# A change to a kernel

A Trainium2 kernel in Tile. Each change is traced through the code before it is run; then its result is given, and at the end why.

## The inputs

From the reference program:

~~~python
D_MODEL = 1024
BATCH = 1
SEQ = 256
DEPTH = 2
N_A_LAYERS = DEPTH // 2
N_B_LAYERS = DEPTH - N_A_LAYERS
DN_HEADS = 8
DN_HEAD_K = 128
DN_HEAD_V = 128
DN_CONV = 4
DN_CHUNK = 64
DN_KEY_WIDTH = DN_HEADS * DN_HEAD_K
DN_VAL_WIDTH = DN_HEADS * DN_HEAD_V
DN_QKV_WIDTH = 2 * DN_KEY_WIDTH + DN_VAL_WIDTH
DN_IN_WIDTH = DN_QKV_WIDTH + DN_VAL_WIDTH + 2 * DN_HEADS
NSA_HEADS = 16
NSA_KV_GROUPS = 4
NSA_HEAD_DIM = 64
NSA_REP = NSA_HEADS // NSA_KV_GROUPS
NSA_WIDTH = NSA_HEADS * NSA_HEAD_DIM
N_BRANCH = 3
CMP_BLOCK = 32
CMP_STRIDE = 16
CMP_HIDDEN = 128
SEL_BLOCK = 64
SEL_TOPK = 16
WINDOW = 512
Q_BLOCK = 128
FORCED_SCORE = 1.0e4
NSA_IN_WIDTH = NSA_WIDTH + N_BRANCH * NSA_WIDTH + N_BRANCH * NSA_HEADS
SHARED_KV_WIDTH = N_BRANCH * 2 * NSA_KV_GROUPS * NSA_HEAD_DIM
ROPE_THETA = 10000.0
NORM_EPS = 1e-6
DEEPNORM_ALPHA = (2.0 * DEPTH) ** 0.25
DEEPNORM_BETA = (8.0 * DEPTH) ** -0.25
kernel_name = 'yoco_gdn_nsa_deepnorm_hybrid'
~~~

The reference program's inputs, by name, type and shape:

~~~text
x: float32 [1, 256, 1024]
a_w_in: float32 [1, 1024, 4112]
a_conv_w: float32 [1, 4, 3072]
a_a_log: float32 [1, 8]
a_dt_bias: float32 [1, 8]
a_norm_w: float32 [1, 128]
a_w_out: float32 [1, 1024, 1024]
a_ln_w: float32 [1, 1024]
a_ln_b: float32 [1, 1024]
s_w_kv: float32 [1024, 1536]
s_pe_k: float32 [32, 64]
s_pe_v: float32 [32, 64]
s_w1_k: float32 [32, 64, 128]
s_w2_k: float32 [128, 64]
s_w1_v: float32 [32, 64, 128]
s_w2_v: float32 [128, 64]
b_w_in: float32 [1, 1024, 4144]
b_w_out: float32 [1, 1024, 1024]
b_ln_w: float32 [1, 1024]
b_ln_b: float32 [1, 1024]
~~~

## The kernel

This version passes the check below.

~~~python
import math
from contextlib import ExitStack
import numpy as np
import concourse.bass as bass
import concourse.tile as tile
from concourse import mybir
from concourse._compat import with_exitstack
F32 = mybir.dt.float32
F32R = mybir.dt.float32r
BF16 = mybir.dt.bfloat16
AF = mybir.ActivationFunctionType
ALU = mybir.AluOpType
AX = mybir.AxisListType
PSUM = bass.MemoryType.PSUM
P = 128
T = 256
D = 1024
NH = 8
SQRT2 = float((2.0 * 2) ** 0.25)
EPS = 1e-6
UNIT = 129 * 128
NRAW, NSPL, AHEAD, NPOOL, NWARM = 3, 8, 3, 320, 10
NEG = -1e30
C_ID, C_TRI, C_SUF, C_M16, C_BLK, NCON_A = 0, 128, 256, 384, 512, 520
C_CM0, C_CM1, C_ROW, C_BD, C_ROPE, C_KC, NCON_B = 0, 272, 544, 548, 552, 1064, 1192
def make_consts():
    c = np.zeros((P, NCON_A), np.float32)
    p = np.arange(P)[:, None]
    f = np.arange(P)[None, :]
    c[:, C_ID:C_ID + P] = p == f
    c[:, C_TRI:C_TRI + P] = p <= f
    c[:, C_SUF:C_SUF + P] = p > f
    c[:, C_M16:C_M16 + P] = (p // 32 == f // 32) & (p % 32 < 16) & (f % 32 >= 16)
    c[:, C_BLK:C_BLK + 8] = p // 16 == np.arange(8)[None, :]
    ca = c
    c = np.zeros((P, NCON_B), np.float32)
    cm = np.where(f <= p, np.float32(0), np.float32(NEG))
    n = np.arange(16)[None, :]
    for off, t in ((C_CM0, p), (C_CM1, p + P)):
        c[:, off:off + P] = cm
        c[:, off + P:off + 2 * P] = cm
        c[:, off + 256:off + 272] = np.where((n < 15) & (16 * n + 31 <= t), np.float32(0), np.float32(NEG))
    c[:, C_ROW:C_ROW + 1] = p >= 31
    c[:32, C_BD:C_BD + 2] = p[:32] // 16 == np.arange(2)[None, :]
    half = 32
    inv = (10000.0 ** (-np.arange(half, dtype=np.float64) / half)).astype(np.float32)
    def tab(pos):
        ang = pos.astype(np.float32)[:, None] * inv[None, :]
        co, si = np.cos(ang).astype(np.float32), np.sin(ang).astype(np.float32)
        return np.concatenate([co, co], 1), np.concatenate([-si, si], 1)
    for t in range(2):
        co, si = tab(np.arange(P) + t * P)
        s = np.float32(64 ** -0.5)
        for i, a in enumerate((co * s, si * s, co, si)):
            o = C_ROPE + (t * 4 + i) * 64
            c[:, o:o + 64] = a
    co, si = tab(np.minimum(np.arange(16) * 16 + 31, 255))
    for i, a in enumerate((co, si)):
        a = np.concatenate([a.T, a.T], 0)
        c[:, C_KC + i * 64:C_KC + (i + 1) * 64] = np.tile(a, (1, 4))
    return ca, c
@with_exitstack
def trunk(ctx: ExitStack, tc: tile.TileContext, I: dict, out: bass.AP, dbg=None):
    nc = tc.nc
    V, S, G, PE = nc.vector, nc.scalar, nc.gpsimd, nc.tensor
    cp = ctx.enter_context(tc.tile_pool(name="cp", bufs=1))
    ring = ctx.enter_context(tc.tile_pool(name="ring", bufs=4))
    xp_ = ctx.enter_context(tc.tile_pool(name="xp", bufs=1))
    sm = ctx.enter_context(tc.tile_pool(name="sm", bufs=2))
    dr = ctx.enter_context(tc.tile_pool(name="dr", bufs=1, space=bass.MemoryType.DRAM))
    pj = ctx.enter_context(tc.tile_pool(name="pj", bufs=2, space=PSUM))
    ph = ExitStack()
    pg = ph.enter_context(tc.tile_pool(name="pg", bufs=6, space=PSUM))
    b8 = ph.enter_context(tc.tile_pool(name="b8", bufs=8))
    b4 = ph.enter_context(tc.tile_pool(name="b4", bufs=3))
    wk = ph.enter_context(tc.tile_pool(name="wk", bufs=3))
    def big(name, shape, dt=F32):
        return b8.tile(shape, dt, tag="b8", name=name)
    def xtile(tag, name, dt=F32R, shape=(P, 8, T)):
        return xp_.tile(list(shape), dt, tag=tag, name=name)
    def bank(name):
        return pg.tile([P, 512], F32, tag="pg", name=name)
    def pjb(name):
        return pj.tile([P, 512], F32, tag="pj", name=name)
    def dump(name, ap):
        if dbg is not None and name in dbg:
            nc.sync.dma_start(dbg[name], ap)
    order = ([("wqkv", i) for i in range(24)] + [("wz", i) for i in range(8)] +
             [("wo", i) for i in range(8)] + [("skv", i) for i in range(4, 12)] +
             [("skv", i) for i in range(0, 4)] + [("bq", i) for i in range(4)] +
             [("w1", i) for i in range(4)] + [("bq", i) for i in range(4, 8)] +
             [("bz", i) for i in range(24)] + [("bo", i) for i in range(8)])
    index = {k: i for i, k in enumerate(order)}
    raws, splits = {}, {}
    state = {"l": 0, "s": 0}
    def load_to(n):
        while state["l"] < min(n, len(order)):
            k = order[state["l"]]
            t = ring.tile([P, 1024], F32, tag="raw", name=f"raw_{k[0]}_{k[1]}", bufs=NRAW)
            nc.sync.dma_start(t, I[k[0]][k[1]])
            raws[k] = t
            state["l"] += 1
    def split_to(n):
        while state["s"] < min(n, len(order)):
            load_to(state["s"] + NRAW)
            k = order[state["s"]]
            state["s"] += 1
            if k[0] == "w1":
                continue
            r = raws[k]
            h = ring.tile([P, 1024], F32R, tag="whi", name=f"hi_{k[0]}_{k[1]}", bufs=NSPL)
            l = ring.tile([P, 1024], F32R, tag="wlo", name=f"lo_{k[0]}_{k[1]}", bufs=NSPL)
            S.copy(h, r)
            for e, c in ((G, slice(0, NPOOL)), (V, slice(NPOOL, 1024))):
                e.tensor_tensor(l[:, c], r[:, c], h[:, c].bitcast(F32), op=ALU.subtract)
            splits[k] = (h, l)
    def get(k):
        split_to(index[k] + AHEAD)
        return raws[k] if k[0] == "w1" else splits[k]
    def fm_part(ps, k, half, ah, al_):
        wh, wl = get(k)
        wh = wh.rearrange("p (k f) -> p k f", k=8)
        wl = wl.rearrange("p (k f) -> p k f", k=8)
        for kt in range(4 * half, 4 * half + 4):
            PE.matmul(ps[:, 0:T], wh[:, kt, :], ah[:, kt, :], start=kt == 0, stop=False)
            PE.matmul(ps[:, 0:T], wh[:, kt, :], al_[:, kt, :], start=False, stop=False)
            PE.matmul(ps[:, 0:T], wl[:, kt, :], ah[:, kt, :], start=False, stop=kt == 7)
    def proj_fm(k, ah, al_, name):
        ps = pjb(name)
        for half in range(2):
            fm_part(ps, k, half, ah, al_)
        return ps
    def tm_part(ps, k, part, t, ah, al_):
        wh, wl = get(k)
        wh = wh.rearrange("p (k f) -> p k f", k=2)
        wl = wl.rearrange("p (k f) -> p k f", k=2)
        tt = slice(t * P, (t + 1) * P)
        for k4 in range(2):
            kt = part * 2 + k4
            PE.matmul(ps, ah[:, kt, tt], wh[:, k4, :], start=kt == 0, stop=False)
            PE.matmul(ps, al_[:, kt, tt], wh[:, k4, :], start=False, stop=False)
            PE.matmul(ps, ah[:, kt, tt], wl[:, k4, :], start=False, stop=kt == 7)
    fills = []
    def fill(n):
        for _ in range(n):
            if fills:
                fills.pop(0)()
    def add_tm(w, c, ts_, ah, al_, done):
        pst = {}
        def unit(part, t):
            if part == 0:
                pst[t] = pjb(f"p{w}{c}{t}")
            tm_part(pst[t], (w, 4 * c + part), part, t, ah, al_)
            if part == 3:
                done(c, t, pst[t])
        for part in range(4):
            for t in ts_:
                fills.append(lambda part=part, t=t: unit(part, t))
    xT = big("xT", [P, 8, T])
    wba = cp.tile([P, 8, 16], F32, name="wba")
    nc.scalar.dma_start(wba, I["wba"])
    for q in range(4):
        nc.sync.dma_start(xT[:, 2 * q:2 * q + 2, :], I["xT"][:, 2 * q:2 * q + 2, :])
    load_to(1)
    al = cp.tile([P, 2, NH], F32, name="al")
    nc.scalar.dma_start(al, I["al"].partition_broadcast(P))
    con = cp.tile([P, NCON_A], F32, name="con")
    nc.gpsimd.dma_start(con, I["ca"])
    cw = cp.tile([P, 24, 4], F32, name="cw")
    nc.gpsimd.dma_start(cw, I["cw"])
    load_to(2)
    nw = cp.tile([P, 1], F32, name="nw")
    nc.gpsimd.dma_start(nw, I["nw"])
    ident = con[:, C_ID:C_ID + P]
    tri = con[:, C_TRI:C_TRI + P]
    ones = cp.tile([P, 1], F32, name="ones")
    V.memset(ones, 1.0)
    mhalf = cp.tile([P, 16], F32, name="mhalf")
    G.memset(mhalf, -0.5)
    phalf = cp.tile([P, 16], F32, name="phalf")
    G.memset(phalf, 0.5)
    xh = xtile("xh", "xh")
    xl = xtile("xl", "xl")
    for q in range(4):
        c = slice(2 * q, 2 * q + 2)
        S.copy(xh[:, c, :], xT[:, c, :])
        V.tensor_tensor(xl[:, c, :], xT[:, c, :], xh[:, c, :].bitcast(F32), op=ALU.subtract)
    gps = bank("gps")
    warm = wk.tile([P, 512], BF16, tag="w1", name="warm", bufs=6)
    V.memset(warm, 0.0)
    wps = pjb("warm")
    for _ in range(NWARM):
        PE.matmul(wps, warm[:, 0:P], warm, start=True, stop=True)
    for kt in range(8):
        PE.matmul(gps[0:16, T:2 * T], wba[:, kt, :], xT[:, kt, :], start=kt == 0, stop=kt == 7)
    split_to(2)
    ba = wk.tile([16, T], F32, tag="w1", name="ba", bufs=6)
    V.tensor_copy(ba, gps[0:16, T:2 * T])
    for t in range(2):
        PE.transpose(gps[:, t * 16:(t + 1) * 16], ba[:, t * P:(t + 1) * P], ident[0:16, 0:16])
    lg = gps[:, 0:32].rearrange("p (t a h) -> p t a h", t=2, a=2)
    ea = cp.tile([P, NH], F32, name="ea")
    S.activation(ea, al[:, 0, :], AF.Exp)
    beta = cp.tile([P, 2, NH], F32, name="beta")
    S.activation(beta, lg[:, :, 0, :], AF.Exp, scale=-1.0)
    V.tensor_scalar_add(beta, beta, 1.0)
    V.reciprocal(beta, beta)
    s_ = cp.tile([P, 2, NH], F32, name="s_")
    V.tensor_tensor(s_, lg[:, :, 1, :], al[:, 1:2, :].to_broadcast([P, 2, NH]), op=ALU.add)
    na = cp.tile([P, 2, NH], F32, name="na")
    V.tensor_scalar(na, s_, -1.0, None, op0=ALU.mult)
    V.tensor_tensor(na, na, s_, op=ALU.min)
    e_ = cp.tile([P, 2, NH], F32, name="e_")
    S.activation(e_, na, AF.Exp)
    y_ = cp.tile([P, 2, NH], F32, name="y_")
    V.tensor_scalar_add(y_, e_, 2.0)
    V.reciprocal(y_, y_)
    V.tensor_tensor(y_, y_, e_, op=ALU.mult)
    y2 = cp.tile([P, 2, NH], F32, name="y2")
    V.tensor_tensor(y2, y_, y_, op=ALU.mult)
    po = cp.tile([P, 2, NH], F32, name="po")
    V.tensor_scalar(po, y2, 1.0 / 17.0, None, op0=ALU.mult)
    for k in (15, 13, 11, 9, 7, 5, 3):
        V.scalar_tensor_tensor(po, po, 1.0 / k, y2, op0=ALU.add, op1=ALU.mult)
    V.scalar_tensor_tensor(po, po, 1.0, y_, op0=ALU.add, op1=ALU.mult)
    V.tensor_scalar(s_, s_, 0.0, None, op0=ALU.max)
    V.scalar_tensor_tensor(po, po, 2.0, s_, op0=ALU.mult, op1=ALU.add)
    g = cp.tile([P, 2, NH], F32, name="g")
    for t in range(2):
        V.scalar_tensor_tensor(g[:, t, :], po[:, t, :], -1.0, ea, op0=ALU.mult, op1=ALU.mult)
    dump("g", g)
    dump("beta", beta)
    cps = bank("cps")
    gc = cp.tile([P, 24], F32, name="gc")
    def decay():
        PE.matmul(cps[:, 0:16], tri, g.rearrange("p t h -> p (t h)"), start=True, stop=True)
        PE.matmul(cps[:, 16:24], con[:, C_SUF:C_SUF + P], g[:, 0, :], start=True, stop=True)
        V.tensor_copy(gc, cps[:, 0:24])
        for q in range(2):
            hs = slice(4 * q, 4 * q + 4)
            rows = [bank(f"gr{q}{t}") for t in range(2)]
            for t in range(2):
                for h in range(4):
                    PE.matmul(rows[t][:, h * P:(h + 1) * P], g[:, t, 4 * q + h:4 * q + h + 1].to_broadcast([P, P]),
                              tri, start=True, stop=True)
            for h in range(4):
                hh = 4 * q + h
                r0, r1 = rows[0][:, h * P:(h + 1) * P], rows[1][:, h * P:(h + 1) * P]
                V.tensor_scalar(E1[:, hh, 0:P], r0, gc[:, hh:hh + 1], 0.0, op0=ALU.subtract, op1=ALU.min)
                V.tensor_scalar(E1[:, hh, P:T], r1, gc[:, 16 + hh:17 + hh], 0.0, op0=ALU.add, op1=ALU.min)
                V.tensor_scalar(E2[:, hh, :], r1, gc[:, 8 + hh:9 + hh], 0.0, op0=ALU.subtract, op1=ALU.min)
            S.activation(E1[:, hs, :], E1[:, hs, :], AF.Exp)
            S.activation(E2[:, hs, :], E2[:, hs, :], AF.Exp)
            trib = tri[:, None, :].to_broadcast([P, 4, P])
            G.tensor_tensor(E1[:, hs, 0:P], E1[:, hs, 0:P], trib, op=ALU.mult)
            G.tensor_tensor(E2[:, hs, :], E2[:, hs, :], trib, op=ALU.mult)
    E1 = big("E1", [P, NH, T])
    E2 = b4.tile([P, NH, P], F32, tag="b4", name="E2")
    def conv_silu(ps, hd, dst):
        y = wk.tile([P, T], F32, tag="w1", name=f"cv{hd}", bufs=6)
        S.activation(y, ps[:, 0:T], AF.Copy, scale=cw[:, hd, 3:4])
        for i in (2, 1, 0):
            s = 3 - i
            V.scalar_tensor_tensor(y[:, s:], ps[:, 0:T - s], cw[:, hd, i:i + 1], y[:, s:],
                                   op0=ALU.mult, op1=ALU.add)
        S.activation(dst, y, AF.Silu)
    kf = big("kf", [P, NH, T])
    MT1 = big("MT1", [P, NH, T])
    MT2 = b4.tile([P, NH, P], F32, tag="b4", name="MT2")
    AT1, AT2 = E1, E2
    ssk = cp.tile([P, NH, 2], F32, name="ssk")
    sb = cp.tile([P, NH, 2], F32, name="sb")
    nk = cp.tile([P, NH, 2], F32, name="nk")
    scrM = dr.tile([2 * NH * UNIT], F32, name="scrM")
    scrX = dr.tile([2, P, 256], F32, name="scrX")
    def diag_ap(t):
        return bass.AP(tensor=t.tensor, offset=t.offset, ap=[[16 * 128 + 16, 128], [128, 16], [1, 16]])
    def post_k(h):
        kk = bank(f"kk{h}")
        PE.matmul(kk[:, 0:T], kf[:, h, 0:P], kf[:, h, :], start=True, stop=True)
        PE.matmul(kk[:, T:T + P], kf[:, h, P:T], kf[:, h, P:T], start=True, stop=True)
        for t in range(2):
            dg = wk.tile([P, P], F32, tag="w1", name=f"dg{h}{t}", bufs=6)
            V.tensor_tensor_reduce(out=dg, in0=kk[:, t * T:t * T + P], in1=ident, scale=1.0, scalar=0.0,
                                   op0=ALU.mult, op1=ALU.add, accum_out=ssk[:, h, t:t + 1])
        V.tensor_scalar_add(ssk[:, h, :], ssk[:, h, :], EPS)
        G.tensor_tensor(nk[:, h, :], ssk[:, h, :], phalf[:, 0:2], op=ALU.pow)
        V.reciprocal(sb[:, h, :], ssk[:, h, :])
        V.tensor_tensor(sb[:, h, :], sb[:, h, :], beta[:, :, h], op=ALU.mult)
        V.scalar_tensor_tensor(MT1[:, h, :], kk[:, 0:T], sb[:, h, 0:1], E1[:, h, :], op0=ALU.mult, op1=ALU.mult)
        V.scalar_tensor_tensor(MT2[:, h, :], kk[:, T:T + P], sb[:, h, 1:2], E2[:, h, :],
                               op0=ALU.mult, op1=ALU.mult)
        if h % 4 == 3:
            for t in range(2):
                src = MT1[:, h - 3:h + 1, 0:P] if t == 0 else MT2[:, h - 3:h + 1, :]
                d = bass.AP(tensor=scrM.tensor, offset=scrM.offset + (t * NH + h - 3) * UNIT,
                            ap=[[128, 128], [UNIT, 4], [1, 128]])
                nc.gpsimd.dma_start(d, src)
    Vt = big("Vt", [P, 2, NH, P])
    vfs = {}
    def post_v(h):
        vt = bank(f"vt{h}")
        for t in range(2):
            PE.transpose(vt[:, t * P:(t + 1) * P], vfs[h][:, t * P:(t + 1) * P], ident)
        for t in range(2):
            S.activation(Vt[:, t, h, :], vt[:, t * P:(t + 1) * P], AF.Copy, scale=nk[:, h, t:t + 1])
    for h in range(NH):
        ps = proj_fm(("wqkv", 2 * h), xh, xl, f"pv{h}")
        if h == 0:
            decay()
        else:
            post_k(h - 1)
        vfs[h] = wk.tile([P, T], F32, tag="w1", name=f"vf{h}", bufs=6)
        conv_silu(ps, 2 * NH + h, vfs[h])
        ps = proj_fm(("wqkv", 2 * h + 1), xh, xl, f"pk{h}")
        if h:
            post_v(h - 1)
        conv_silu(ps, h, kf[:, h, :])
    ya = wk.tile([P, 2, 16, 16], F32, tag="Y", name="ya", bufs=4)
    yb = wk.tile([P, 2, 16, 16], F32, tag="Y", name="yb", bufs=4)
    Bd, Xs, XsT, fs_ = ya[:, 0], ya[:, 1], yb[:, 0], yb[:, 1]
    G.memset(Xs, 0.0)
    for r in range(16):
        G.memset(Xs[:, r, r:r + 1], 1.0)
    Xc = wk.tile([P, 2, 16, 16], F32, tag="Y", name="Xc", bufs=4)
    X = [None, None]
    blk = con[:, C_BLK:C_BLK + 8]
    m16 = con[:, C_M16:C_M16 + P][:, None, :].to_broadcast([P, NH, P])
    Ms, Ys = [None, None], {}
    lo, hi = slice(0, 64), slice(64, 128)
    def inv_substitute():
        nc.gpsimd.dma_start(Bd, diag_ap(scrM))
        for r in range(15):
            n = 15 - r
            tm = fs_
            V.tensor_tensor(tm[:, 0:n, 0:r + 1], Bd[:, r, r + 1:16].unsqueeze(2).to_broadcast([P, n, r + 1]),
                            Xs[:, r:r + 1, 0:r + 1].to_broadcast([P, n, r + 1]), op=ALU.mult)
            V.tensor_tensor(Xs[:, r + 1:16, 0:r + 1], Xs[:, r + 1:16, 0:r + 1], tm[:, 0:n, 0:r + 1],
                            op=ALU.subtract)
        V.tensor_copy(XsT, Xs.rearrange("p a b -> p b a"))
        nc.gpsimd.dma_start(scrX[0], Xs.rearrange("p a b -> p (a b)"))
        nc.gpsimd.dma_start(scrX[1], XsT.rearrange("p a b -> p (a b)"))
        for m in range(2):
            nc.gpsimd.dma_start(Xc[:, m], bass.AP(tensor=scrX.tensor, offset=scrX.offset + m * P * 256,
                                                  ap=[[16, 128], [2048, 16], [1, 16]]))
    def inv_expand(t):
        X[t] = big(f"X{t}", [P, 2, NH, P])
        for m in range(2):
            xo = X[t][:, m].rearrange("p u (b i) -> p u b i", b=8)
            V.tensor_tensor(xo, Xc[:, m, t * 8:(t + 1) * 8, None, :].to_broadcast([P, 8, 8, 16]),
                            blk[:, None, :, None].to_broadcast([P, 8, 8, 16]), op=ALU.mult)
        Ms[t] = b4.tile([P, NH, P], F32, tag="b4", name=f"Ms{t}")
        G.tensor_tensor(Ms[t], MT1[:, :, 0:P] if t == 0 else MT2, m16, op=ALU.mult)
    def inv_y16(t, q):
        yp = bank(f"yp{t}{q}")
        for h in range(4):
            PE.matmul(yp[:, h * P:(h + 1) * P], Ms[t][:, 4 * q + h, :], X[t][:, 0, 4 * q + h, :],
                      start=True, stop=True)
        Ys[t, q] = wk.tile([P, 4, P], F32, tag="Y", name=f"Y{t}{q}", bufs=4)
        S.copy(Ys[t, q].rearrange("p a b -> p (a b)"), yp)
    def inv_x16(t, q):
        Y = Ys[t, q]
        x1p = bank(f"x1p{t}{q}")
        x2p = bank(f"x2p{t}{q}")
        for h in range(4):
            PE.matmul(x1p[:, h * P:(h + 1) * P], X[t][:, 1, 4 * q + h, :], Y[:, h, :], start=True, stop=True)
            PE.matmul(x2p[:, h * P:(h + 1) * P], Y[:, h, :], X[t][:, 1, 4 * q + h, :], start=True, stop=True)
        for m, pp in ((0, x1p), (1, x2p)):
            xx = X[t][:, m, 4 * q:4 * q + 4, :].rearrange("p a b -> p (a b)")
            V.tensor_tensor(xx, xx, pp, op=ALU.subtract)
    def inv_y32(t):
        yp = bank(f"y32{t}")
        for h in range(NH):
            for b in range(2):
                l_, h_ = slice(64 * b, 64 * b + 32), slice(64 * b + 32, 64 * b + 64)
                M_ = MT1[l_, h, h_] if t == 0 else MT2[l_, h, h_]
                PE.matmul(yp[h_, h * 32:(h + 1) * 32], M_, X[t][l_, 0, h, l_], start=True, stop=True)
        Ys[t, 2] = wk.tile([P, NH, 32], F32, tag="Y", name=f"Y32{t}", bufs=4)
        for b in range(2):
            h_ = slice(64 * b + 32, 64 * b + 64)
            S.copy(Ys[t, 2][h_].rearrange("p a b -> p (a b)"), yp[h_, 0:256])
    def inv_x32(t):
        Y = Ys[t, 2]
        xp = bank(f"x32{t}")
        for h in range(NH):
            for b in range(2):
                l_, h_ = slice(64 * b, 64 * b + 32), slice(64 * b + 32, 64 * b + 64)
                PE.matmul(xp[h_, h * 32:(h + 1) * 32], X[t][h_, 1, h, h_], Y[h_, h, :], start=True, stop=True)
                PE.matmul(xp[l_, h * 32:(h + 1) * 32], Y[h_, h, :], X[t][h_, 1, h, h_], start=True, stop=True)
        for b in range(2):
            l_, h_ = slice(64 * b, 64 * b + 32), slice(64 * b + 32, 64 * b + 64)
            S.mul(X[t][h_, 0, :, l_], xp[h_, 0:256].rearrange("p (a b) -> p a b", a=8), -1.0)
            V.tensor_scalar(X[t][l_, 1, :, h_], xp[l_, 0:256].rearrange("p (a b) -> p a b", a=8), -1.0, None,
                            op0=ALU.mult)
    def inv_y64(t):
        yp = bank(f"y64{t}")
        for h in range(NH):
            M_ = MT1[lo, h, hi] if t == 0 else MT2[lo, h, hi]
            PE.matmul(yp[hi, h * 64:(h + 1) * 64], M_, X[t][lo, 0, h, lo], start=True, stop=True)
        Ys[t, 3] = wk.tile([P, NH, 64], F32, tag="Y", name=f"Y64{t}", bufs=4)
        S.copy(Ys[t, 3][hi].rearrange("p a b -> p (a b)"), yp[hi, :])
    def inv_x64(t):
        xp = bank(f"x64{t}")
        for h in range(NH):
            PE.matmul(xp[lo, h * 64:(h + 1) * 64], Ys[t, 3][hi, h, :], X[t][hi, 1, h, hi], start=True, stop=True)
        V.tensor_scalar(X[t][lo, 1, :, hi], xp[lo, :].rearrange("p (a b) -> p a b", a=8), -1.0, None, op0=ALU.mult)
    sqp = cps
    qfs = {}
    def post_q(h):
        qf = qfs[h]
        sq = wk.tile([P, T], F32, tag="w1", name=f"sq{h}", bufs=6)
        S.activation(sq, qf, AF.Square)
        qk = bank(f"qk{h}")
        PE.matmul(qk[:, 0:T], kf[:, h, 0:P], qf, start=True, stop=True)
        PE.matmul(qk[:, T:T + P], kf[:, h, P:T], qf[:, P:T], start=True, stop=True)
        for t in range(2):
            PE.matmul(sqp[:, 32 + t * 8 + h:33 + t * 8 + h], sq[:, t * P:(t + 1) * P], ones, start=True, stop=True)
        V.scalar_tensor_tensor(AT1[:, h, :], qk[:, 0:T], sb[:, h, 0:1], E1[:, h, :], op0=ALU.mult, op1=ALU.mult)
        V.scalar_tensor_tensor(AT2[:, h, :], qk[:, T:T + P], sb[:, h, 1:2], E2[:, h, :],
                               op0=ALU.mult, op1=ALU.mult)
    steps = {2: [lambda: inv_expand(0)], 3: [lambda: inv_expand(1), lambda: inv_y16(0, 0)],
             4: [lambda: inv_y16(0, 1), lambda: inv_x16(0, 0), lambda: inv_y16(1, 0)],
             5: [lambda: inv_x16(0, 1), lambda: inv_y16(1, 1), lambda: inv_x16(1, 0)],
             6: [lambda: inv_y32(0), lambda: inv_x16(1, 1), lambda: inv_x32(0)],
             7: [lambda: inv_y32(1), lambda: inv_y64(0), lambda: inv_x32(1)]}
    for h in range(NH):
        ps = proj_fm(("wqkv", 16 + h), xh, xl, f"pq{h}")
        if h == 0:
            post_k(NH - 1)
            inv_substitute()
        else:
            post_q(h - 1)
        if h == 1:
            post_v(NH - 1)
        qfs[h] = wk.tile([P, T], F32, tag="w1", name=f"qf{h}", bufs=6)
        conv_silu(ps, NH + h, qfs[h])
        for f in steps.get(h, ()):
            f()
    dump("MT1", MT1)
    zs = big("zs", [P, 2, D])
    def z_done(c, t, ps):
        S.activation(zs[:, t, c * 512:(c + 1) * 512], ps, AF.Silu)
    for c in range(2):
        add_tm("wz", c, (0, 1), xh, xl, z_done)
    lnp = {}
    def load_ln(nm, t):
        lnp[nm] = t
        nc.gpsimd.dma_start(t, I[nm].partition_broadcast(P))
    Z1 = Vt
    ops = {}
    def s_z1(q):
        zp = bank(f"z1p{q}")
        for h in range(4):
            PE.matmul(zp[:, h * P:(h + 1) * P], X[0][:, 1, 4 * q + h, :], Vt[:, 0, 4 * q + h, :],
                      start=True, stop=True)
        S.copy(Z1[:, 0, 4 * q:4 * q + 4, :].rearrange("p a b -> p (a b)"), zp)
    def s_lp(q):
        lp = bank(f"lp{q}")
        for h in range(4):
            PE.matmul(lp[:, h * P:(h + 1) * P], MT1[:, 4 * q + h, P:T], Z1[:, 0, 4 * q + h, :], start=True, stop=True)
        v2 = Vt[:, 1, 4 * q:4 * q + 4, :].rearrange("p a b -> p (a b)")
        V.tensor_tensor(v2, v2, lp, op=ALU.subtract)
    def s_z2(q):
        zp = bank(f"z2p{q}")
        for h in range(4):
            PE.matmul(zp[:, h * P:(h + 1) * P], X[1][:, 1, 4 * q + h, :], Vt[:, 1, 4 * q + h, :],
                      start=True, stop=True)
        S.copy(Z1[:, 1, 4 * q:4 * q + 4, :].rearrange("p a b -> p (a b)"), zp)
    def s_o1(q):
        op = ops[0, q] = bank(f"o1{q}")
        for h in range(4):
            PE.matmul(op[:, h * P:(h + 1) * P], AT1[:, 4 * q + h, 0:P], Z1[:, 0, 4 * q + h, :], start=True, stop=True)
    def s_o2(q):
        op = ops[1, q] = bank(f"o2{q}")
        for h in range(4):
            c = slice(h * P, (h + 1) * P)
            PE.matmul(op[:, c], AT1[:, 4 * q + h, P:T], Z1[:, 0, 4 * q + h, :], start=True, stop=False)
            PE.matmul(op[:, c], AT2[:, 4 * q + h, :], Z1[:, 1, 4 * q + h, :], start=False, stop=True)
    rr, ogs = {}, {}
    epsq = cp.tile([P, 2, NH], F32, name="epsq")
    def rms(t, q):
        sq = wk.tile([P, 4, P], F32, tag="Y", name=f"osq{t}{q}", bufs=4)
        S.activation(sq.rearrange("p a b -> p (a b)"), ops[t, q], AF.Square)
        ms = sm.tile([P, 4], F32, tag="ms", name=f"ms{t}{q}")
        V.tensor_reduce(ms, sq, axis=AX.X, op=ALU.add)
        V.scalar_tensor_tensor(ms, ms, 1.0 / 128, epsq[:, t, 4 * q:4 * q + 4], op0=ALU.mult, op1=ALU.add)
        rr[t, q] = sm.tile([P, 4], F32, tag="r", name=f"r{t}{q}", bufs=4)
        G.tensor_tensor(rr[t, q], ms, mhalf[:, 0:4], op=ALU.pow)
    def gate(t, q):
        og = ogs[t, q] = wk.tile([P, 4, P], F32, tag="Y", name=f"og{t}{q}", bufs=4)
        for h in range(4):
            c = (4 * q + h) * P
            V.scalar_tensor_tensor(og[:, h, :], ops[t, q][:, h * P:(h + 1) * P], rr[t, q][:, h:h + 1],
                                   zs[:, t, c:c + P], op0=ALU.mult, op1=ALU.mult)
    def out_t(t, q):
        tp = bank(f"otp{t}{q}")
        for h in range(4):
            PE.transpose(tp[:, h * P:(h + 1) * P], ogs[t, q][:, h, :], ident)
        oh = oTh[:, 4 * q:4 * q + 4, t * P:(t + 1) * P]
        tp3 = tp.rearrange("p (a b) -> p a b", a=4)
        S.activation(oh, tp3, AF.Copy, scale=nw)
        V.scalar_tensor_tensor(oTl[:, 4 * q:4 * q + 4, t * P:(t + 1) * P], tp3, nw, oh.bitcast(F32),
                               op0=ALU.mult, op1=ALU.subtract)
    fill(1)
    post_q(NH - 1)
    V.tensor_scalar(epsq, sqp[:, 32:48].rearrange("p (t h) -> p t h", t=2), EPS, EPS * 128,
                    op0=ALU.add, op1=ALU.mult)
    inv_x64(0)
    inv_y64(1)
    fill(1)
    s_z1(0)
    s_z1(1)
    inv_x64(1)
    fill(1)
    s_lp(0)
    s_lp(1)
    s_o1(0)
    fill(2)
    s_z2(0)
    s_z2(1)
    rms(0, 0)
    fill(2)
    s_o2(0)
    rms(1, 0)
    fill(2)
    gate(0, 0)
    gate(1, 0)
    s_o1(1)
    rms(0, 1)
    fill(2)
    oTh = big("oTh", [P, 8, T], F32R)
    oTl = big("oTl", [P, 8, T], F32R)
    out_t(0, 0)
    s_o2(1)
    rms(1, 1)
    fill(2)
    out_t(1, 0)
    fill(4)
    xt_ = big("xtok", [P, 2, D])
    nc.scalar.dma_start(xt_, I["xtok"])
    lna = big("lna", [P, 2, D])
    load_ln("alw", lna[:, 0, :])
    load_ln("alb", lna[:, 1, :])
    gate(0, 1)
    gate(1, 1)
    dump("Z", Z1)
    def residual_ln(pst, xin, t, w, b, dst):
        st = sm.tile([P, 2, 6], F32, tag="st", name=f"st_{w}{t}")
        for c in range(2):
            cc = slice(c * 512, (c + 1) * 512)
            V.scalar_tensor_tensor(dst[:, cc], xin[:, cc], SQRT2, pst[c], op0=ALU.mult, op1=ALU.add)
            V.bn_stats(st[:, c, :], dst[:, cc])
        mv = sm.tile([P, 2], F32, tag="mv", name=f"mv_{w}{t}")
        V.bn_aggr(mv, st.rearrange("p a b -> p (a b)"))
        V.tensor_scalar_add(mv[:, 1:2], mv[:, 1:2], EPS)
        G.tensor_tensor(mv[:, 1:2], mv[:, 1:2], mhalf[:, 0:1], op=ALU.pow)
        for c in range(2):
            cc = slice(c * 512, (c + 1) * 512)
            V.scalar_tensor_tensor(dst[:, cc], dst[:, cc], mv[:, 0:1], lnp[w][:, cc], op0=ALU.subtract, op1=ALU.mult)
            V.scalar_tensor_tensor(dst[:, cc], dst[:, cc], mv[:, 1:2], lnp[b][:, cc], op0=ALU.mult, op1=ALU.add)
    def transpose_split(src, t, q, dh, dl, nb):
        tp = nb(f"tp_{dh.name}{t}{q}")
        for h in range(4):
            c = (4 * q + h) * P
            PE.transpose(tp[:, h * P:(h + 1) * P], src[:, c:c + P], ident)
        tp3 = tp[:, 0:512].rearrange("p (a b) -> p a b", a=4)
        oh = dh[:, 4 * q:4 * q + 4, t * P:(t + 1) * P]
        S.copy(oh, tp3)
        V.tensor_tensor(dl[:, 4 * q:4 * q + 4, t * P:(t + 1) * P], tp3, oh.bitcast(F32), op=ALU.subtract)
    x1 = xtile("x1", "x1", F32, (P, 2, D))
    x1h = xtile("xh", "x1h")
    x1l = xtile("xl", "x1l")
    po_ = {}
    def o_done(c, t, ps):
        po_[t, c] = ps
        if c == 1:
            residual_ln([po_[t, 0], po_[t, 1]], xt_[:, t, :], t, "alw", "alb", x1[:, t, :])
    for t in range(2):
        for c in range(2):
            add_tm("wo", c, (t,), oTh, oTl, o_done)
    fill(2)
    out_t(0, 1)
    out_t(1, 1)
    fill(2)
    fill(12)
    for q in range(2):
        transpose_split(x1[:, 0, :], 0, q, x1h, x1l, bank)
    dump("x1", x1)
    ph.close()
    ph = ctx.enter_context(ExitStack())
    ps_ = ph.enter_context(tc.tile_pool(name="ps", bufs=2, space=PSUM))
    pt_ = ph.enter_context(tc.tile_pool(name="pt", bufs=1, space=PSUM))
    b8 = ph.enter_context(tc.tile_pool(name="b8b", bufs=2))
    wk = ph.enter_context(tc.tile_pool(name="wkb", bufs=2))
    cb = wk.tile([P, NCON_B], F32, name="cb", bufs=1)
    nc.gpsimd.dma_start(cb, I["cb"])
    w2 = wk.tile([P, 320], F32, name="w2", bufs=1)
    nc.gpsimd.dma_start(w2, I["w2"])
    wg = wk.tile([P, 8, 48], F32, tag="zz0", name="wg", bufs=1)
    nc.gpsimd.dma_start(wg, I["bg"])
    def sbank(name):
        return ps_.tile([P, 2, 512], F32, tag="s", name=name)
    def tbank(name):
        return pt_.tile([P, 512], F32, tag="t", name=name)
    def obank(name):
        return pt_.tile([P, 512], F32, tag="o", name=name)
    def rope(src, n, t, which, name):
        co = cb[:, C_ROPE + (t * 4 + which) * 64:C_ROPE + (t * 4 + which + 1) * 64]
        si = cb[:, C_ROPE + (t * 4 + which + 1) * 64:C_ROPE + (t * 4 + which + 2) * 64]
        s3 = src.rearrange("p (a d) -> p a d", d=64)
        A = wk.tile([P, n, 64], F32, tag="ra", name=f"ra{name}", bufs=6)
        B = wk.tile([P, n, 64], F32, tag="ra", name=f"rb{name}", bufs=6)
        V.tensor_tensor(A, s3, co[:, None, :].to_broadcast([P, n, 64]), op=ALU.mult)
        V.tensor_tensor(B[:, :, 0:32], s3[:, :, 32:64], si[:, None, 0:32].to_broadcast([P, n, 32]), op=ALU.mult)
        V.tensor_tensor(B[:, :, 32:64], s3[:, :, 0:32], si[:, None, 32:64].to_broadcast([P, n, 32]), op=ALU.mult)
        G.tensor_tensor(A, A, B, op=ALU.add)
        res = []
        for q in range(n // 4):
            HL = wk.tile([P, 4, 2, 64], F32R, tag="hl", name=f"hl{name}{q}", bufs=3)
            a4 = A[:, 4 * q:4 * q + 4, :]
            S.copy(HL[:, :, 0, :], a4)
            V.tensor_tensor(HL[:, :, 1, :], a4, HL[:, :, 0, :].bitcast(F32), op=ALU.subtract)
            res.append(HL.rearrange("p a b d -> p a (b d)").bitcast(F32))
        return res
    kh = wk.tile([P, 4, 528], F32R, name="kh", bufs=1)
    kl = wk.tile([P, 4, 528], F32R, name="kl", bufs=1)
    vt_ = wk.tile([P, 2, 2, 4, 65], F32, name="vtok", bufs=1)
    for a in range(2):
        for t in range(2):
            G.memset(vt_[:, a, t, :, 64:65], 1.0)
    kq = []
    def kv_done(c, t, ps):
        kind = c - 1
        S.copy(vt_[:, kind, t, :, 0:64], ps[:, 256:512].rearrange("p (a d) -> p a d", d=64))
        HL, = rope(ps[:, 0:256], 4, t, 2, f"k{kind}{t}")
        kq.append((kind, t, HL))
    def k_post():
        kind, t, HL = kq.pop(0)
        tp = tbank(f"ktp{kind}{t}")
        for g_ in range(4):
            PE.transpose(tp[:, g_ * P:(g_ + 1) * P], HL[:, g_, :], ident)
        tp3 = tp.rearrange("p (a b) -> p a b", a=4)
        c0 = t * 272 + kind * P
        c = slice(c0, c0 + P)
        S.copy(kh[0:64, :, c], tp3[0:64])
        V.tensor_copy(kh[64:128, :, c], tp3[0:64])
        S.copy(kl[0:64, :, c], tp3[64:128])
        V.tensor_copy(kl[64:128, :, c], tp3[64:128])
    for t in range(2):
        for c in (1, 2):
            add_tm("skv", c, (t,), x1h, x1l, kv_done)
    fill(6)
    for q in range(2):
        transpose_split(x1[:, 1, :], 1, q, x1h, x1l, tbank if q else obank)
    k_post()
    fill(4)
    k_post()
    fill(4)
    k_post()
    fill(2)
    C2 = wk.tile([P, 2, 8, 5, 16], F32, tag="zz3", name="C2", bufs=1)
    G.memset(C2[:, :, :, 4, :], 0.0)
    for a, nm in enumerate(("pek", "pev")):
        pe_ = sm.tile([P, 16], F32, tag="pe", name=nm)
        nc.gpsimd.dma_start(pe_, I[nm])
        for m in range(2):
            G.tensor_copy(C2[:, a, :, 4, m], pe_[:, m * 8:(m + 1) * 8])
    for a in range(2):
        for gp in range(2):
            ps = proj_fm(("skv", 2 * a + gp), x1h, x1l, f"pc{a}{gp}")
            pv = ps[:, 0:T].rearrange("p (n m c) -> p m n c", n=16, m=8, c=2)
            for g2 in range(2):
                src = pv[64 * g2:64 * g2 + 64]
                S.copy(C2[0:64, a, :, 2 * gp + g2, :], src[:, :, :, 0])
                V.tensor_copy(C2[64:128, a, :, 2 * gp + g2, :], src[:, :, :, 1])
            if kq:
                k_post()
    hid = wk.tile([P, 2, 4, 16], F32, name="hid", bufs=1)
    G.memset(hid, 0.0)
    vbd = wk.tile([32, 4, 2, 65], F32, name="vbd", bufs=1)
    bd = cb[0:32, C_BD:C_BD + 2]
    def compress(a):
        w1 = [get(("w1", 2 * a + n0)).rearrange("p (m h) -> p m h", m=8) for n0 in range(2)]
        hp = tbank(f"hp{a}") if a else obank(f"hp{a}")
        for m in range(16):
            n0 = m // 8
            PE.matmul(hp[:, 0:75], w1[n0][:, m % 8, :], C2[:, a, m % 8, :, n0:n0 + 15], start=m == 0, stop=m == 15)
        hb = sm.tile([P, 1], F32, tag="hb", name=f"hb{a}")
        V.tensor_copy(hb, hp[:, 60:61])
        S.activation(hid[:, a, :, 0:15], hp[:, 0:60].rearrange("p (g n) -> p g n", g=4), AF.Silu, bias=hb)
    def compressed_k():
        kcp = obank("kcp")
        hk = hid[:, 0].rearrange("p g n -> p (g n)")
        PE.matmul(kcp[:, 0:64], w2[:, 0:128], hk, start=True, stop=True)
        PE.matmul(kcp[:, 64:128], w2[:, 128:256], hk, start=True, stop=True)
        kc = sm.tile([P, 64], F32, tag="kc", name="kc")
        kc2 = sm.tile([P, 64], F32, tag="kc2", name="kc2")
        V.tensor_tensor(kc, kcp[:, 0:64], cb[:, C_KC:C_KC + 64], op=ALU.mult)
        V.tensor_tensor(kc2, kcp[:, 64:128], cb[:, C_KC + 64:C_KC + 128], op=ALU.mult)
        V.tensor_tensor(kc, kc, kc2, op=ALU.add)
        kc3 = kc.rearrange("p (g n) -> p g n", g=4)
        S.copy(kh[:, :, 256:272], kc3)
        V.tensor_tensor(kl[:, :, 256:272], kc3, kh[:, :, 256:272].bitcast(F32), op=ALU.subtract)
    def compressed_v():
        vcp = tbank("vcp")
        for g_ in range(4):
            hr = sm.tile([P, 2, 16], F32, tag="hr", name=f"hr{g_}")
            G.tensor_copy(hr, hid[:, 1, g_:g_ + 1, :].to_broadcast([P, 2, 16]))
            PE.matmul(vcp[0:32, g_ * 64:(g_ + 1) * 64], hr.rearrange("p a b -> p (a b)"), w2[:, 256:320],
                      start=True, stop=True)
        for g_ in range(4):
            V.tensor_tensor(vbd[:, g_, :, 0:64], vcp[0:32, None, g_ * 64:(g_ + 1) * 64].to_broadcast([32, 2, 64]),
                            bd[:, :, None].to_broadcast([32, 2, 64]), op=ALU.mult)
        G.tensor_copy(vbd[:, :, :, 64], bd[:, None, :].to_broadcast([32, 4, 2]))
    qT = [b8.tile([P, 8, T], F32R, tag="b8", name=f"qT{i}") for i in range(2)]
    qq = []
    def q_done(c, t, ps):
        for q, HL in enumerate(rope(ps, 8, t, 0, f"q{c}{t}")):
            qq.append((c, t, q, HL))
    def q_post():
        c, t, q, HL = qq.pop(0)
        tp = tbank(f"qtp{c}{t}{q}")
        for h in range(4):
            PE.transpose(tp[:, h * P:(h + 1) * P], HL[:, h, :], ident)
        S.copy(qT[c][:, 4 * q:4 * q + 4, t * P:(t + 1) * P], tp.rearrange("p (a b) -> p a b", a=4))
    zz = {}
    def bz_done(c, t, ps):
        i = 2 * t + c // 3
        if i not in zz:
            zz[i] = wk.tile([P, 1536], F32, tag=f"zz{i}", name=f"zz{i}", bufs=1)
        th = wk.tile([P, 512], F32, tag="ra", name=f"th{c}{t}", bufs=6)
        S.activation(th, ps, AF.Tanh, scale=0.5)
        V.scalar_tensor_tensor(zz[i][:, (c % 3) * 512:(c % 3 + 1) * 512], th, 1.0, ps, op0=ALU.add, op1=ALU.mult)
    def zview(t, c0, n):
        i, o = c0 // 1536, c0 % 1536
        return zz[2 * t + i][:, o:o + n]
    add_tm("bq", 0, (0, 1), x1h, x1l, q_done)
    fill(4)
    compress(0)
    fill(2)
    compress(1)
    compressed_k()
    fill(2)
    compressed_v()
    add_tm("bq", 1, (0, 1), x1h, x1l, q_done)
    for i in range(4):
        fill(2)
        q_post()
    for c in range(6):
        add_tm("bz", c, (0, 1), x1h, x1l, bz_done)
    for i in range(4):
        fill(1)
        q_post()
    wgh = wk.tile([P, 8, 48], F32R, tag="zz2", name="wgh", bufs=1)
    wgl = wk.tile([P, 8, 48], F32R, tag="zz1", name="wgl", bufs=1)
    S.copy(wgh, wg)
    V.tensor_tensor(wgl, wg, wgh.bitcast(F32), op=ALU.subtract)
    gt = cp.tile([P, 2, 48], F32, name="gt")
    for t in range(2):
        ps = obank(f"pgt{t}")
        for kt in range(8):
            tt = slice(t * P, (t + 1) * P)
            PE.matmul(ps[:, 0:48], x1h[:, kt, tt], wgh[:, kt, :], start=kt == 0, stop=False)
            PE.matmul(ps[:, 0:48], x1l[:, kt, tt], wgh[:, kt, :], start=False, stop=False)
            PE.matmul(ps[:, 0:48], x1h[:, kt, tt], wgl[:, kt, :], start=False, stop=kt == 7)
        S.activation(gt[:, t, :], ps[:, 0:48], AF.Exp, scale=-1.0)
        V.tensor_scalar(gt[:, t, :], gt[:, t, :], 1.0, 2.0, op0=ALU.add, op1=ALU.mult)
        V.reciprocal(gt[:, t, :], gt[:, t, :])
    g0 = gt[:, 0, :].rearrange("p (h b) -> p h b", b=3)[:, :, 0]
    V.tensor_scalar(g0, g0, cb[:, C_ROW:C_ROW + 1], None, op0=ALU.mult)
    ob = [wk.tile([P, D], F32, tag="ob", name=f"ob{t}") for t in range(2)]
    units = []
    for g_ in range(4):
        units += [(0, 4 * g_ + 2 * i) for i in range(2)]
        units += [(1, 4 * g_ + i) for i in range(4)]
    U = {}
    def scores(u):
        t, h = u
        sp = sbank(f"s{t}{h}")
        for j in range(2):
            hh = h + j if t == 0 else h
            lq = qT[hh // 8][:, hh % 8, t * P:(t + 1) * P]
            n = 272 if t == 0 or j == 0 else 256
            c0 = 272 if t == 1 and j == 1 else 0
            for i, kk in enumerate((kh, kl)):
                PE.matmul(sp[:, j, 0:n], lq, kk[:, hh // 4, c0:c0 + n], start=i == 0, stop=i == 1)
        U[u] = [sp]
    def softmax(u):
        t, h = u
        sp = U[u][0]
        cm = cb[:, C_CM0:C_CM0 + 272] if t == 0 else cb[:, C_CM1:C_CM1 + 272]
        if t == 0:
            V.tensor_tensor(sp[:, :, 0:272], sp[:, :, 0:272], cm[:, None, :].to_broadcast([P, 2, 272]), op=ALU.add)
        else:
            V.tensor_tensor(sp[:, 1, 0:256], sp[:, 1, 0:256], cm[:, 0:256], op=ALU.add)
            V.tensor_tensor(sp[:, 0, 256:272], sp[:, 0, 256:272], cm[:, 256:272], op=ALU.add)
        mx = sm.tile([P, 6], F32, tag="mx", name=f"mx{t}{h}", bufs=4)
        pt = wk.tile([P, 2, 2, P], F32, tag="hl", name=f"pt{t}{h}", bufs=3)
        Pc = U[u + ("c",)]
        s4 = sp[:, :, 0:256].rearrange("p j (b k) -> p j b k", b=2)
        if t == 0:
            V.tensor_reduce(mx[:, 0:4].rearrange("p (j b) -> p j b", j=2), s4, axis=AX.X, op=ALU.max, negate=True)
            V.tensor_reduce(mx[:, 4:6], sp[:, :, 256:272], axis=AX.X, op=ALU.max, negate=True)
            for j in range(2):
                for b in range(2):
                    S.activation(pt[:, j, b, :], s4[:, j, b, :], AF.Exp, bias=mx[:, 2 * j + b:2 * j + b + 1])
                S.activation(Pc[:, j, :], sp[:, j, 256:272], AF.Exp, bias=mx[:, 4 + j:5 + j])
        else:
            V.tensor_reduce(mx[:, 0:2], s4.rearrange("p j b k -> p b j k"), axis=AX.XY, op=ALU.max, negate=True)
            V.tensor_reduce(mx[:, 4:5], sp[:, 0, 256:272], axis=AX.X, op=ALU.max, negate=True)
            for b in range(2):
                S.activation(pt[:, :, b, :], s4[:, :, b, :], AF.Exp, bias=mx[:, b:b + 1])
            S.activation(Pc[:, h % 2, :], sp[:, 0, 256:272], AF.Exp, bias=mx[:, 4:5])
        U[u].append(pt)
    def transposes(u):
        t, h = u
        pt = U[u][1]
        tp = tbank(f"ptp{t}{h}")
        for j in range(2):
            for b in range(2):
                PE.transpose(tp[:, (2 * j + b) * P:(2 * j + b + 1) * P], pt[:, j, b, :], ident)
        PT = wk.tile([P, 2, 2, P], F32, tag="ra", name=f"PT{t}{h}", bufs=6)
        (S.copy if U["n"] % 2 else V.tensor_copy)(PT.rearrange("p a b c -> p (a b c)"), tp)
        U["n"] += 1
        U[u].append(PT)
    def readout(t, h):
        g_ = h // 4
        last = U[(t, h) if t == 0 else (t, h + 1)][0]
        PE.transpose(last[0:32, 1, 272:400], U[t, h, "c"].rearrange("p a b -> p (a b)"), ident)
        PcT = wk.tile([32, P], F32, tag="PcT", name=f"PcT{t}{h}", bufs=2)
        S.copy(PcT, last[0:32, 1, 272:400])
        op = obank(f"op{t}{h}")
        o3 = op[:, 0:390].rearrange("p (r b d) -> p r b d", r=2, b=3)
        for r in range(2):
            PT = U[0, h][2] if t == 0 else U[1, h + r][2]
            for b in range(2):
                if t == 0:
                    PE.matmul(o3[:, r, 1 + b, :], PT[:, r, b, :], vt_[:, b, 0, g_, :], start=True, stop=True)
                else:
                    for j in range(2):
                        PE.matmul(o3[:, r, 1 + b, :], PT[:, j, b, :], vt_[:, b, j, g_, :], start=j == 0, stop=j == 1)
        PE.matmul(o3[:, :, 0, :], PcT, vbd[:, g_, :, :], start=True, stop=True)
        rc = sm.tile([P, 2, 3], F32, tag="rc", name=f"rc{t}{h}")
        V.reciprocal(rc, o3[:, :, :, 64])
        V.tensor_tensor(rc, rc, gt[:, t, h * 3:h * 3 + 6].rearrange("p (r b) -> p r b", b=3), op=ALU.mult)
        W = wk.tile([P, 2, 3, 64], F32, tag="W", name=f"W{t}{h}", bufs=2)
        for r in range(2):
            G.tensor_tensor(W[:, r], zview(t, (h + r) * 192, 192).rearrange("p (b d) -> p b d", b=3),
                            rc[:, r, :, None].to_broadcast([P, 3, 64]), op=ALU.mult)
        V.tensor_tensor(W, W, o3[:, :, :, 0:64], op=ALU.mult)
        o_ = ob[t][:, h * 64:h * 64 + 128].rearrange("p (r d) -> p r d", r=2)
        G.tensor_tensor(o_, W[:, :, 0, :], W[:, :, 1, :], op=ALU.add)
        G.tensor_tensor(o_, o_, W[:, :, 2, :], op=ALU.add)
    U["n"] = 0
    for t in range(2):
        for h in range(0, 16, 2):
            U[t, h, "c"] = None
    def start(u):
        t, h = u
        if t == 0 or h % 2 == 0:
            U[t, h, "c"] = wk.tile([P, 2, 16], F32, tag="Pc", name=f"Pc{t}{h}", bufs=4)
        elif t == 1:
            U[t, h, "c"] = U[t, h - 1, "c"]
        scores(u)
    fill(12)
    n = len(units)
    for i in range(n + 2):
        if i < n:
            start(units[i])
            fill(1)
        if 1 <= i <= n:
            transposes(units[i - 1])
        if i < n:
            softmax(units[i])
        if i >= 2:
            t, h = units[i - 2]
            if t == 0:
                readout(t, h)
            elif h % 2:
                readout(t, h - 1)
        fill(1)
    fill(len(fills))
    dump("ob0", ob[0])
    bTh = xtile("xh", "bTh")
    bTl = xtile("xl", "bTl")
    pb_ = {}
    load_ln("blw", wk.tile([P, 1536], F32, tag="zz0", name="blw", bufs=1)[:, 0:D])
    load_ln("blb", wk.tile([P, 1536], F32, tag="zz1", name="blb", bufs=1)[:, 0:D])
    def bo_done(c, t, ps):
        pb_[t, c] = ps
        if c == 1:
            yo = wk.tile([P, D], F32, tag="ob", name=f"yo{t}")
            residual_ln([pb_[t, 0], pb_[t, 1]], x1[:, t, :], t, "blw", "blb", yo)
            nc.sync.dma_start(out[t * P:(t + 1) * P, :], yo)
    for t in range(2):
        for q in range(2):
            transpose_split(ob[t], t, q, bTh, bTl, tbank if q else obank)
        for c in range(2):
            add_tm("bo", c, (t,), bTh, bTl, bo_done)
        fill(8)
def _fm(w, cols, n):
    a = w[:, cols].reshape(8, P, n, P)
    return np.ascontiguousarray(a.transpose(2, 1, 0, 3)).reshape(n, P, 1024)
def _tm(w, cols, n):
    a = w[:, cols].reshape(4, 2, P, n, 512)
    return np.ascontiguousarray(a.transpose(3, 0, 2, 1, 4)).reshape(4 * n, P, 1024)
def layout(inp):
    A = {k: np.asarray(v) for k, v in inp.items()}
    x = A["x"][0]
    w = A["a_w_in"][0]
    r = np.arange
    o = {}
    o["xT"] = x.T.reshape(8, P, T).transpose(1, 0, 2)
    o["xtok"] = x.reshape(2, P, D).transpose(1, 0, 2)
    vk = [r(b + P * h, b + P * h + P) for h in range(NH) for b in (2048, 1024)]
    o["wqkv"] = _fm(w, np.concatenate(vk + [r(1024)]), 24)
    o["wz"] = _tm(w, r(3072, 4096), 2)
    o["wba"] = w[:, 4096:4112].reshape(8, P, 16).transpose(1, 0, 2)
    cw = A["a_conv_w"][0].reshape(4, 24, P)
    cw = cw[:, np.concatenate([r(8, 16), r(0, 8), r(16, 24)])]
    o["cw"] = cw.transpose(2, 1, 0)
    o["al"] = np.stack([A["a_a_log"][0], A["a_dt_bias"][0]])
    o["nw"] = A["a_norm_w"][0].reshape(P, 1)
    o["wo"] = _tm(A["a_w_out"][0], r(1024), 2)
    o["alw"], o["alb"] = A["a_ln_w"][0], A["a_ln_b"][0]
    o["blw"], o["blb"] = A["b_ln_w"][0], A["b_ln_b"][0]
    kv = A["s_w_kv"]
    o["skv"] = np.concatenate([_fm(kv, r(512), 4), _tm(kv, r(512, 1536), 2)])
    o["w1"] = np.concatenate([A[k].reshape(2, 8, 2, 64, 128).transpose(0, 2, 3, 1, 4).reshape(2, P, 1024)
                              for k in ("s_w1_k", "s_w1_v")])
    for k in ("k", "v"):
        o["pe" + k] = A["s_pe_" + k].reshape(16, 2, 64).transpose(1, 2, 0).reshape(P, 16)
    w2 = A["s_w2_k"]
    sw = np.concatenate([w2[:, 32:], w2[:, :32]], 1)
    o["w2"] = np.concatenate([w2, w2, sw, sw, A["s_w2_v"]], 1)
    b = A["b_w_in"][0]
    o["bq"] = _tm(b, r(1024), 2)
    zc = 1024 + r(3072).reshape(3, 16, 64).transpose(1, 0, 2).reshape(-1)
    o["bz"] = _tm(b, zc, 6)
    gcols = 4096 + r(48).reshape(3, 16).T.reshape(-1)
    o["bg"] = b[:, gcols].reshape(8, P, 48).transpose(1, 0, 2)
    o["bo"] = _tm(A["b_w_out"][0], r(1024), 2)
    o["ca"], o["cb"] = make_consts()
    return {k: np.ascontiguousarray(v) for k, v in o.items()}
def kernel(**inputs):
    import concourse.bacc as _bacc
    import concourse.tile as _tile
    from concourse.bass_utils import run_bass_kernel_spmd as _run
    nc = _bacc.Bacc("TRN2", target_bir_lowering=False, num_devices=1)
    arrays, aps = {}, {}
    for name, a in layout(inputs).items():
        arrays[f"in_{name}"] = a
        aps[name] = nc.dram_tensor(f"in_{name}", a.shape, mybir.dt.from_np(a.dtype), kind="ExternalInput").ap()
    out = nc.dram_tensor("out_0", (T, D), F32, kind="ExternalOutput").ap()
    with _tile.TileContext(nc) as tc:
        trunk(tc, aps, out)
    r = _run(nc, [arrays], core_ids=[0])
    return np.asarray(r.results[0]["out_0"]).reshape(1, T, D)
~~~

## The check

Each version is built for the chip and then run in the instruction-level simulator with its race detector on. The run must end, and the outputs must be finite and agree with the reference within bounds. A version can fail by a data race, a semaphore race, a deadlock, NaN or inf, wrong values, a read of memory that it has not written, or a refusal by the build. The simulator fills memory that was never written with NaN and refuses most reads of bytes that still belong to an earlier tile. Tile gives a tile its slot at its first write; tiles of one tag take their slots in the order in which the code first writes them, while other ready work may be reordered; a deadlock over slots is found when the kernel is built.

## Change 1, to the kernel above

~~~diff
--- before.py
+++ after.py
@@ -243,17 +243,19 @@
                 for h in range(4):
                     PE.matmul(rows[t][:, h * P:(h + 1) * P], g[:, t, 4 * q + h:4 * q + h + 1].to_broadcast([P, P]),
                               tri, start=True, stop=True)
-            for h in range(4):
-                hh = 4 * q + h
-                r0, r1 = rows[0][:, h * P:(h + 1) * P], rows[1][:, h * P:(h + 1) * P]
-                V.tensor_scalar(E1[:, hh, 0:P], r0, gc[:, hh:hh + 1], 0.0, op0=ALU.subtract, op1=ALU.min)
-                V.tensor_scalar(E1[:, hh, P:T], r1, gc[:, 16 + hh:17 + hh], 0.0, op0=ALU.add, op1=ALU.min)
-                V.tensor_scalar(E2[:, hh, :], r1, gc[:, 8 + hh:9 + hh], 0.0, op0=ALU.subtract, op1=ALU.min)
+            r3 = [r.rearrange("p (h i) -> p h i", h=4) for r in rows]
+            def col(o):
+                return gc[:, o + 4 * q:o + 4 * q + 4, None].to_broadcast([P, 4, P])
+            V.tensor_tensor(E1[:, hs, 0:P], r3[0], col(0), op=ALU.subtract)
+            V.tensor_tensor(E1[:, hs, P:T], r3[1], col(16), op=ALU.add)
+            V.tensor_tensor(E2[:, hs, :], r3[1], col(8), op=ALU.subtract)
+            for e in (E1[:, hs, 0:P], E2[:, hs, :]):
+                G.affine_select(e, e, pattern=[[0, 4], [1, P]], base=0, channel_multiplier=-1,
+                                compare_op=ALU.is_ge, fill=NEG)
+        for q in range(2):
+            hs = slice(4 * q, 4 * q + 4)
             S.activation(E1[:, hs, :], E1[:, hs, :], AF.Exp)
             S.activation(E2[:, hs, :], E2[:, hs, :], AF.Exp)
-            trib = tri[:, None, :].to_broadcast([P, 4, P])
-            G.tensor_tensor(E1[:, hs, 0:P], E1[:, hs, 0:P], trib, op=ALU.mult)
-            G.tensor_tensor(E2[:, hs, :], E2[:, hs, :], trib, op=ALU.mult)
     E1 = big("E1", [P, NH, T])
     E2 = b4.tile([P, NH, P], F32, tag="b4", name="E2")
     def conv_silu(ps, hd, dst):
~~~

### Trace

1. The diff touches only `decay()`.
 - The per-head `V.tensor_scalar` loop over `E1`/`E2`, which reads `rows` (PSUM tag `pg`) and `gc`, is removed.
 - `r3`, views of the two banks as [128, 4, 128], and `col(o)`, a broadcast of four `gc` columns, are added.
 - Three `V.tensor_tensor` per q write `E1[:, hs, 0:P]`, `E1[:, hs, P:T]` and `E2[:, hs, :]`, with no clamp by `min` 0.
 - Two `G.affine_select` per q work in place on `E1[:, hs, 0:P]` and `E2[:, hs, :]` with `fill=NEG`.
 - A second `for q` loop, with its own `hs`, holds the two `Exp` activations.
 - The `trib` multiplies on GpSimd are removed.

 No tile, tag, pool or hand-written semaphore is added.

2. Names and first writers. `E1` and `E2` are assigned after `def decay` but before the call `if h == 0: decay()`, so the closure finds them. `col` reads `q` when called, in the same trip of the loop. `hs` in the first loop comes from the retained line `hs = slice(4 * q, 4 * q + 4)`, and the second loop sets it again. The comprehension variable `r` is local, and `e` names nothing else inside `decay`. `NEG` is the module constant -1e30. `gc` is written whole by `V.tensor_copy(gc, cps[:, 0:24])` ahead of the loop.

3. Column arithmetic. `gc` columns 0 to 7 hold the prefix sums for t=0, 8 to 15 those for t=1, and 16 to 23 the suffix sums for t=0.
 - At q=0, `col(0)` is 0:4, `col(8)` is 8:12 and `col(16)` is 16:20.
 - At q=1 they are 4:8, 12:16 and 20:24, the last ending exactly at the tile's width of 24.

 The removed code used `hh`, `8 + hh` and `16 + hh` with `hh = 4 * q + h`, so the columns match. `gc[:, a:b, None]` has shape [128, 4, 1] and broadcasts to [128, 4, 128]. `r3[t][:, h, i]` is bank column 128h + i, the former `r0`/`r1` slice. All operands of each instruction share one shape.

4. Are the Vector operands legal? Each `tensor_tensor` has one input in PSUM (`r3`) and one in SBUF (`gc`), with output in SBUF. The Trainium skill's PSUM page allows a Vector instruction at most one tensor input from PSUM, and that limit is met. Everything is fp32 and starts at partition 0, and there is just one SBUF tensor input, so the hazard of two SBUF inputs in different quadrants does not arise.

5. Does the select keep the right triangle? With `base=0`, `channel_multiplier=-1` and `pattern=[[0, 4], [1, P]]`, the tested value at partition p, head h, column i is i - p. `is_ge` keeps i >= p. `tri` is `p <= f`, the same set with the diagonal included. For p=0 all columns stay; for p=64 columns 64 to 127 stay; for p=127 only column 127 stays. The zero step over 4 heads repeats the mask, as `trib` did. Both views have free dims [4, 128], which the pattern matches.

6. Could the missing `min` with 0 let an exponential overflow? `g` is `po * -1 * ea`, with `po` a softplus and `ea` an exponential, so `g` is not positive.
 - In `E1[:, :, 0:P]`, the entry is prefix(i) - prefix(p). For i >= p that is a sum of non-positive terms; for i < p it is positive, but it is replaced by -1e30 before `Exp`.
 - `E2` has the same form over t=1.
 - `E1[:, hs, P:T]` is not masked: its entry is prefix1(i) plus the suffix of t=0 after p, from `C_SUF` = `p > f`. Both terms are non-positive.

 Only rounding near the diagonal could give a tiny positive exponent, with a factor of about 1. The clamp was redundant wherever the value survives.

7. What becomes of the filled entries? `Exp` receives -1e30 in fp32, a finite number. The ScalarE pages describe a low saturation branch for each function and -Inf mapping to 0 for exp. The same magnitude also reaches `Exp` in `softmax`, through `C_CM0` and `C_CM1` filled with `NEG`. The result is 0, and the former value was exp(0) · 0 = 0. Readers `MT1`, `MT2`, `AT1` and `AT2` then multiply by the same factors as before. No NaN forms: the subtraction precedes the fill, and the select replaces rather than adds.

8. Engine limits of the select. GpSimd may not touch PSUM. Here both its operands are slices of `E1` or `E2`, which live in the SBUF pools `b8` and `b4`. Output equals input element for element, and each Q7 core works on its own 16 partitions, so consecutive Pool instructions do not read another core's partitions. The Trainium skill does not describe the operand order of this instruction; `e, e` makes the first two interchangeable, and the rest are keywords.

9. Ordering. Chain per q: PE writes `rows`, Vector reads and writes `E1`/`E2`, GpSimd rewrites, ScalarE applies `Exp` in place, and `post_k` reads on Vector. All of these are Tile-tracked accesses, so each cross-engine edge gets a wait from the declared APs. The removed GpSimd multiplies came after `Exp`, and their edge to `post_k` is replaced by the edge from ScalarE. For q=1 the Vector writes touch heads 4 to 7 while GpSimd and ScalarE may be on heads 0 to 3; those are disjoint bytes.

10. Can slots lock up? Tag `pg` has 6 slots: `gps`, `cps`, then `gr00`, `gr01`, `gr10`, `gr11` fill six. The next, `kk0`, takes `gps` or a finished `gr` bank. The `gr` banks are freed after their Vector reads, earlier in the chain than GpSimd or ScalarE, so the moved activations hold no PSUM. The first write of `E1` and then `E2` remains in that order, between `xT` and `kf` for `b8`. No SBUF total changes.

11. Weighing. No fault was reached. The riskiest new access is the in-place `G.affine_select` with the clamp gone. It is closed by the mask i - p >= 0 matching `c[:, C_TRI:C_TRI + P] = p <= f`, and by running ahead of `S.activation(E1[:, hs, :], E1[:, hs, :], AF.Exp)`. What remains is a builder rule on that instruction that the lines do not show. The forecast is a pass.

Verdict before the run: it passes the check (chance of passing: 88 in 100).

### Result

The version passed the check.

## Why change 1 passed

A near version produced NaN or inf:

~~~text
NonfiniteError: dt.float32@E1_195_set+1024:[[2048, 128], [1, 1024]]_acted has 1268 nonfinite elements, 0.9674072265625%
~~~

From that version to this one:

~~~diff
--- before.py
+++ after.py
@@ -250,11 +250,11 @@
             V.tensor_tensor(E1[:, hs, P:T], r3[1], col(16), op=ALU.add)
             V.tensor_tensor(E2[:, hs, :], r3[1], col(8), op=ALU.subtract)
+            for e in (E1[:, hs, 0:P], E2[:, hs, :]):
+                G.affine_select(e, e, pattern=[[0, 4], [1, P]], base=0, channel_multiplier=-1,
+                                compare_op=ALU.is_ge, fill=NEG)
         for q in range(2):
             hs = slice(4 * q, 4 * q + 4)
             S.activation(E1[:, hs, :], E1[:, hs, :], AF.Exp)
             S.activation(E2[:, hs, :], E2[:, hs, :], AF.Exp)
-            for e in (E1[:, hs, 0:P], E2[:, hs, :]):
-                G.affine_select(e, e, pattern=[[0, 4], [1, P]], base=0, channel_multiplier=-1,
-                                compare_op=ALU.is_ge, fill=0.0)
     E1 = big("E1", [P, NH, T])
     E2 = b4.tile([P, NH, P], F32, tag="b4", name="E2")
~~~

The clamp `op1=ALU.min` is gone, so entries with i < p carry prefix(i) - prefix(p), a sum of -g terms, which is positive and can be large. `G.affine_select(e, e, ..., fill=NEG)` overwrites exactly those entries before `S.activation(E1[:, hs, :], E1[:, hs, :], AF.Exp)`. `Exp` therefore sees -1e30 or a surviving decay that is at most zero apart from rounding.

The unmasked half `E1[:, hs, P:T]` is safe without a clamp: it adds a prefix and a suffix of non-positive `g`.

The near version ran `Exp` first and masked with `fill=0.0` afterwards. Its message points at an `E1` write of 128 × 1024 elements, with 1268 nonfinite; 1268 / 131072 is 0.967 percent, so the printed figure is a percentage. The view has 1024 elements per partition, four heads of 256, and its `+1024` offset is likely heads 4 to 7 (q=1). The `_acted` suffix fits the activation, whose output overflowed in entries that the later select would have zeroed; the check fired at the write. The rule comes from the code and the message: the mask must stand before the exponential once the clamp is gone. In the earlier passing kernel, `min` with 0.0 kept the masked half finite before the multiply by `trib`. Behaviour on the chip: not run.

The trace in hindsight. The forecast was right, and for the real cause. Step 6 decided it: the positive entries for i < p are "replaced by -1e30 before `Exp`", with step 5's mask i - p >= 0 checked against `tri`.

Step 7 is false where it cites "a low saturation branch" for -1e30. The Trainium skill's activation-table page gives low saturation to exponents below the first binade; -1e30 has a large exponent on the negative side and selects the high saturation cubic there. Its result 0 still stands.

The pass settles for the simulator the builder doubt about `affine_select` left in steps 8 and 11, and that `Exp` of -1e30 raises nothing. It settles nothing about the chip.

To carry over. When a clamp in front of an exponential is removed and a mask replaces it, check that the mask overwrites every entry that can be positive before the exponential runs, and that each unmasked part is non-positive by its own sums.
